# A change to a kernel

A Trainium2 kernel in raw Bass. Each change is traced through the code before it is run; then its result is given, and at the end why.

## The inputs

From the reference program:

~~~python
D_MODEL = 1024
BATCH = 1
SEQ = 1024
DEPTH = 1
N_MIXERS = 2
EPS = 1e-6
ATT_Q_HEADS = 16
ATT_KV_HEADS = 4
ATT_GROUP = ATT_Q_HEADS // ATT_KV_HEADS
ATT_HEAD_DIM = 64
WINDOW = 128
ATT_BLOCK = 128
REL_BUCKETS = 32
REL_MAX_DIST = 128
RET_HEADS = 4
RET_QK_DIM = D_MODEL // RET_HEADS
RET_V_DIM = 2 * RET_QK_DIM
RET_CHUNK = 128
ROPE_BASE = 10000.0
FFN_HIDDEN = -(-8 * D_MODEL // (3 * 256)) * 256
CHUNK = 64
N_MOD = 6
M_HEADS = 4
M_QK_DIM = 128
M_V_DIM = 256
M_QK_WIDTH = M_HEADS * M_QK_DIM
M_V_WIDTH = M_HEADS * M_V_DIM
CONV_WIDTH = 4
A_HEADS = 8
Q_LORA = 384
KV_LORA = 256
QK_NOPE = 128
QK_ROPE = 64
V_HEAD = 128
A_V_WIDTH = A_HEADS * V_HEAD
ROPE_THETA = 10000.0
Q_BLOCK = 128
N_BRANCHES = 2
IN_SIZES = (M_QK_WIDTH, M_QK_WIDTH, M_V_WIDTH, M_V_WIDTH, M_HEADS, M_HEADS,
            Q_LORA, KV_LORA, QK_ROPE, N_BRANCHES * D_MODEL)
D_IN = sum(IN_SIZES)
IN_SPLIT_POINTS = tuple(sum(IN_SIZES[:i + 1]) for i in range(len(IN_SIZES) - 1))
N_GROUPS = 4
def setup_inputs(seed=0):
    out = dict(first_inputs(seed))
    for name, value in second_inputs(seed + 1).items():
        if name != "x":
            out[name + "_2"] = value
    return out
def setup_inputs(seed=0):
    import zlib
    import numpy as np
    out = dict(_drawn_inputs(seed))
    spreads = {}
    factors = {'att_sink': 64.0,
     'mix_norm_pre': 3.931,
     'mix_norm_post': 2.864,
     'ffn_norm_pre': 2.675,
     'ffn_norm_post': 3.423,
     'mod_b_2': 3.458,
     'norm1_g_2': 8.0,
     'conv_b_2': 8.0,
     'igate_b_2': 64.0,
     'fgate_b_2': 7.545,
     'q_norm_g_2': 8.0,
     'kv_norm_g_2': 8.0,
     'w_uq_2': 3.751,
     'norm2_g_2': 5.39,
     'b_group_2': 7.762,
     'b_router_2': 8.0,
     'final_norm_g_2': 7.517}
    for name, (base, spread) in spreads.items():
        noise = np.random.default_rng([zlib.crc32(name.encode()), seed]).standard_normal(out[name].shape)
        drawn = base * np.exp(spread * noise) if base else spread * noise
        out[name] = __import__('jax').numpy.asarray(drawn.astype(out[name].dtype))
    for name, factor in factors.items():
        out[name] = (out[name] * factor).astype(out[name].dtype)
    return out
~~~

## The kernel

This version passes the check below. Parts that the changes do not touch are left out, as marked.

~~~python
from contextlib import ExitStack
import numpy as np
import concourse.bass as bass
from concourse import mybir
F32 = mybir.dt.float32
F32R = mybir.dt.float32r
I32 = mybir.dt.int32
U32 = mybir.dt.uint32
ACT = mybir.ActivationFunctionType
ALU = mybir.AluOpType
AX = mybir.AxisListType
P = 128
D = 1024
KD = D // P
S = 1024
# ... lines 16 to 23 left out
A_AT = X_AT + 32 * KIB
B_AT = A_AT + 64 * KIB
# ... lines 26 to 30 left out
class Chip:
    def __init__(self, nc, ctx):
        self.nc, self.sems = nc, []
        self.psum = ctx.enter_context(nc.psum_tensor("psum", [P, 8, HALF], F32))
        at = C_AT
        self.ones = self.place("ones", [P, P], F32, at)
        self.ident = self.place("ident", [P, P], F32, at + 512)
# ... lines 38 to 41 left out
        self.eps = self.place("eps", [P, 1], F32, at + 2176)
        self.x = self.place("x_res", [P, KD, S], F32, X_AT)
    def place(self, name, shape, dt, at):
        return self.nc.alloc_sbuf_tensor_at(name, shape, dt, offset=at)
    def sem(self, name):
# ... lines 47 to 52 stand in the diff
        self.nc.all_engine_barrier()
    def weights(self, name, kw, raw_at=None):
        at = W_AT if raw_at else W_AT + 8 * kw
        raw = self.place(name + "_w_raw", [P, 2, kw], F32, raw_at or W_AT)
# ... lines 57 to 62 stand in the diff
        self.chip, self.w_dram, self.cond_at, self.mod_at, self.COLS, self.slots = chip, w_dram, cond_at, mod_at, cols, slots
        if slots == 2:
            self.w = [chip.place(f"{name}_w{u}", [P, KD, cols], F32, at) for u, at in enumerate(places)]
        else:
            self.w = (chip.place(name + "_w0", [P, self.SPLIT, cols], F32, places[0]),
# ... lines 68 to 71 left out
    def on_sp(self, sp, j, u):
# ... lines 73 to 86 left out
    def on_dve(self, dve, j, u):
# ... lines 88 to 106 left out
    def turn(self, pe, t, slot):
        pe.wait_ge(self.summed, KD * t + KD + KD * self.slots)
        n = self.COLS // P
        for m in range(n):
            mm = pe.matmul(self.chip.psum[:, 4, ds(n * t + m)], self.acc[:, slot, m * P:(m + 1) * P], self.chip.ones[:, 0:1],
                           start=True, stop=True)
        mm.then_inc(self.turned, 1)
    def on_pe(self, pe, j, u):
# ... lines 115 to 128 left out
def rstd_steps(chip, name, width, n, bank, summed, out):
    nc = chip.nc
    root, done = (chip.sem(f"{name}_{s}") for s in ("root", "done"))
    sums = chip.psum[:, bank:bank + n // HALF, :].rearrange("p h t -> p (h t)")
    def on_dve(dve):
# ... lines 134 to 136 left out
    def on_act(act):
        act.wait_ge(summed, 1)
        nc.scalar.activation(out[:], sums, ACT.Sqrt, scale=1.0 / width, bias=chip.eps[:, 0:1]).then_inc(root, 1)
    return on_dve, on_act
def norm_modulate(chip, name, xs, n_k, n, load_x=None, update=None, gain=None, scale_col=None, shift_col=None,
                  hi=None, lo=None, store_x=None, whole=None, beside=None):
# ... lines 143 to 158 left out
    def full(k):
        return whole[:, k, :] if whole is not None else ring[k % 4][:]
# ... lines 161 to 167 left out
    def free_ring(engine, k):
        if whole is None and k >= 4:
            engine.wait_ge(q["hi"], k - 3)
            engine.wait_ge(q["lo"], k - 3)
    with nc.Block() as block:
        @block.sync
        def _(sp):
            if beside:
                beside[0](sp)
            if load_x is not None:
                for u in range(4):
                    sp.dma_start(xs[:, 2 * u:2 * u + 2, :], load_x[:, 2 * u:2 * u + 2, :]).then_inc(x_in[u], 16)
            if store_x is not None:
# ... lines 181 to 183 left out
        def _(pe):
            if update:
                for h in range(nh):
                    mm = nc.tensor.matmul(chip.psum[:, 2 + h, :], chip.ones[:], y_acc[:, h * HALF:(h + 1) * HALF], start=True, stop=True)
                mm.then_inc(y_summed, 1)
            if gain is None:
                return
            if beside:
                beside[1](pe)
            for i in range(pairs):
# ... lines 194 to 197 left out
                for h in range(nh):
                    mm = nc.tensor.matmul(chip.psum[:, h, :], chip.ones[:], ring[2 * i % 4][:, h * HALF:(h + 1) * HALF],
# ... lines 200 to 202 left out
        def _(act):
            if update:
                act1(act)
            if gain is None:
                return
            for k in range(n_k):
                if load_x is not None:
# ... lines 210 to 218 left out
            for k in range(n_k):
                if k % 2 == 0:
                    act.wait_ge(q["t"], k + 1)
                    free_ring(act, k)
                    if scale_col is not None:
# ... lines 224 to 227 left out
                if whole is None:
# ... lines 229 to 231 left out
        def _(dve):
            if gain is not None:
                if scale_col is not None:
# ... lines 235 to 256 left out
            if gain is None:
# ... lines 258 to 262 left out
            if beside:
                beside[2](dve)
            dve2(dve)
            dve.wait_ge(q["coef"], 1)
            for k in range(n_k + 2):
                if k < n_k:
# ... lines 269 to 272 left out
                    if k % 2 == 1:
                        dve.wait_ge(q["t"], n_t)
                        free_ring(dve, k)
                        if scale_col is not None:
                            nc.vector.tensor_scalar(full(k), tt[k % 4][:], coef[:, k:k + 1],
                                                    chip.mod[:, shift_col + k:shift_col + k + 1], ALU.mult, ALU.add).then_inc(q["full_d"], 1)
                        else:
                            nc.vector.tensor_scalar(full(k), tt[k % 4][:], coef[:, k:k + 1], None, ALU.mult).then_inc(q["full_d"], 1)
# ... lines 281 to 287 stand in the diff
    n_kc = n_k // chunks
    w_raw, w_hi, w_lo = chip.weights(name, n_kc * P, raw_at)
    w_in = [chip.sem(f"{name}_w_in{u}") for u in range(2)]
    hi_made, lo_made, used = chip.sem(name + "_w_hi_made"), chip.sem(name + "_w_lo_made"), chip.sem(name + "_used")
    first_lo = chip.sem(name + "_first_lo")
    per = 2 * chunks
    own_first = halves is not None and halves.splits and halves.pair
# ... lines 295 to 297 left out
    tail = chunks * (n_m - 2 * (n_pairs - 1))
    def pairs(engine, body, unroll=False):
        if unroll:
# ... lines 301 to 306 left out
    def tiles(engine, j, steps, work):
        for u in range(steps // chunks):
            work(engine, j, u, sums(u), used, chunks * (2 * j + u + 1) + 2)
    with nc.Block() as block:
        @block.sync
        def _(sp):
# ... lines 313 to 316 left out
            def body(j, is_last, steps):
                for v in range(steps):
# ... lines 319 to 322 left out
                    if on_sp and v % chunks == chunks - 1:
                        on_sp(sp, j, v // chunks)
            pairs(sp, body)
            if "sp" in end:
                end["sp"](sp)
        @block.scalar
        def _(act):
# ... lines 330 to 333 left out
            if halves and halves.splits:
                halves.on_act(act, lambda slot=0: split(slot, slot, 16))
            else:
                split(0, 0, 16)
                if halves:
                    halves.on_act(act)
            if "act" in start:
                start["act"](act)
            def body(j, is_last, steps):
                for v in range(steps):
                    if not (is_last and v == steps - 1) and not (own_first and isinstance(j, int) and j == 0 and v == 0):
                        split((v + 1) % 2, per * j + v + 1, 16 * (chunks * j + (v + 1) // 2 + 1))
                    if on_act and v % chunks == chunks - 1:
                        u = v // chunks
                        on_act(act, j, u, sums(u), used, chunks * (2 * j + u + 1) + 2)
            pairs(act, body, unroll)
            if "act" in end:
                end["act"](act)
        @block.gpsimd
        def _(pool):
            if "pool" in start:
                start["pool"](pool)
            def body(j, is_last, steps, first=False):
                for v in range(steps):
# ... lines 358 to 364 left out
                    if on_pool and v % chunks == chunks - 1:
                        u = v // chunks
                        on_pool(pool, j, u, sums(u), used, chunks * (2 * j + u + 1) + 2)
# ... lines 368 to 371 left out
            if "pool" in end:
                end["pool"](pool)
        @block.vector
        def _(dve):
# ... lines 376 to 378 left out
            if halves and halves.splits:
                halves.on_dve(dve, split_first)
            else:
                split_first()
                if halves:
                    halves.on_dve(dve)
            if "dve" in start:
                start["dve"](dve)
            if on_dve:
                pairs(dve, lambda j, is_last, steps: tiles(dve, j, steps, on_dve), unroll)
            if "dve" in end:
                end["dve"](dve)
# ... lines 391 to 396 stand in the diff
                for v in range(steps):
                    u, c = v // chunks, v % chunks
                    pe.wait_ge(lo_made, per * j + v + 3)
                    if c == 0:
                        banks_read(pe, j, u)
                    for k in range(n_kc):
                        for p3, (w, a) in enumerate(((w_hi, hi), (w_hi, lo), (w_lo, hi))):
                            if first:
                                halves.on_pe(pe, u, k, p3)
                            for h in range(nh):
                                mm = nc.tensor.matmul(chip.psum[:, 2 * u + h, :], w[:, v % 2, k * P:(k + 1) * P],
                                                      (a[u] if isinstance(a, tuple) else a)[:, c * n_kc + k, h * HALF:(h + 1) * HALF],
                                                      start=(c == 0 and k == 0 and p3 == 0),
                                                      stop=(c == chunks - 1 and k == n_kc - 1 and p3 == 2))
                    mm.then_inc(used, 1)
                    if on_pe and c == chunks - 1:
                        on_pe(pe, j, u)
            if own_first:
                halves.first_pair(pe, w_hi, w_lo, hi, lo, lo_made, used)
                for j in range(1, n_pairs):
                    body(j, j == n_pairs - 1, tail if j == n_pairs - 1 else per)
            elif halves:
# ... lines 419 to 422 left out
            else:
                pairs(pe, body, unroll)
            if "pe" in end:
                end["pe"](pe)
def tile_of(t, i):
    return t[:, ds(i), :].rearrange("p m t -> p (m t)")
def project(chip, name, w_dram, n_k, hi, lo, n, y, acc, post_gain, gate_col, chunks=1, raw_at=None, load_x=None, beside=None, halves=None,
            spill=None, other=None):
# ... lines 431 to 435 left out
    def start_sp(sp):
        if beside:
            beside.start_sp(sp)
    def start_pe(pe):
        if beside:
            beside.start_pe(pe)
    def end_dve(dve):
# ... lines 443 to 445 left out
        if beside:
            beside.end_dve(nc.vector)
    def end_pe(pe):
        if beside:
            beside.end_pe(pe)
    y_ring = [chip.place(f"{name}_y{u}", [P, n], F32, FREE_AT + (7 + 4 * u) * KIB) for u in range(2)] if spill is not None else None
    y_sent = [chip.sem(f"{name}_y_sent{u}") for u in range(2)]
    def end_act(act):
        if spill is not None:
            for u in range(2):
                act.wait_ge(y_sent[u], 16 * KD // 2)
    def on_pe(pe, j, u):
        if beside:
            beside.on_pe(pe, j, u)
        if other:
            other.on_pe(pe, 2 * j + u)
    def end_sp(sp):
        if load_x is not None:
            sp.dma_start(chip.x[:], load_x).then_inc(x_in, 16)
            sp.wait_ge(x_in, 16)
    def start_act(act):
        act.sem_inc(copied, 2)
        if gate_col is not None:
            act.wait_ge(coef_made, 1)
    def on_act(act, j, u, sums, used, done):
# ... lines 471 to 473 left out
        if gate_col is None:
            nc.scalar.copy(tile_of(y, 2 * j + u), sums).then_inc(copied, 1)
        elif spill is None:
# ... lines 477 to 483 left out
        if other:
            other.on_act(act, 2 * j + u)
    def start_dve(dve):
        if gate_col is not None:
# ... lines 488 to 490 left out
    def on_dve(dve, j, u, sums, used, done):
        if beside:
            beside.on_dve(nc.vector, j, u)
        dve.wait_ge(squared, 2 * j + u + 1)
        dve.wait_ge(added, 2 * j + u + 1)
        nc.vector.tensor_tensor(acc[:], acc[:], sq[1 - u][:], ALU.add).then_inc(added, 1)
        if other:
            other.on_dve(dve, 2 * j + u)
    gemm(chip, name, w_dram, KD, n_k, hi, lo, n, lambda pe, j, u: pe.wait_ge(copied, 2 * j + u + 1),
# ... lines 500 to 506 stand in the diff
    def __init__(self, chip, y, y_acc, gate_col, post_gain, gain, scale_col, shift_col, hi, lo):
        self.chip, self.y, self.y_acc, self.gate_col, self.post_gain = chip, y, y_acc, gate_col, post_gain
        self.gain, self.scale_col, self.shift_col, self.hi, self.lo = gain, scale_col, shift_col, hi, lo
        self.rstd_y = chip.place("fn_rstd_y", [P, 2, HALF], F32, FREE_AT + 4 * KIB)
        self.rstd = chip.place("fn_rstd", [P, HALF], F32, FREE_AT + 8 * KIB)
# ... lines 512 to 520 left out
        return self.chip.x[:, k, half * HALF:(half + 1) * HALF]
    def start_pe(self, pe):
        chip = self.chip
        for h in range(2):
            pe.matmul(chip.psum[:, 4 + h, :], chip.ones[:], self.y_acc[:, h * HALF:(h + 1) * HALF], start=True, stop=True)\
                .then_inc(self.y_summed, 1)
# ... lines 527 to 532 stand in the diff
            act.wait_ge(self.y_summed, h + 1)
            act.activation(self.rstd_y[:, h, :], chip.psum[:, 4 + h, :], ACT.Sqrt, scale=1.0 / D, bias=chip.eps[:, 0:1]).then_inc(self.y_root, 1)
        split_first()
        for k in range(KD):
            act.wait_ge(self.x_new, k + 1)
            if k >= 2:
# ... lines 539 to 563 left out
    def on_dve(self, dve, split_first):
# ... lines 565 to 590 left out
    def on_pe(self, pe, slot, k, part):
        if slot == 0 and part < 2:
            pe.wait_ge((self.hi_made, self.lo_made)[part], k + 1)
class SecondNorm:
    def __init__(self, chip, gain, scale_col, shift_col, out):
        self.chip, self.gain, self.scale_col, self.shift_col, self.out = chip, gain, scale_col, shift_col, out
# ... lines 597 to 602 left out
    def on_act(self, act, m):
# ... lines 604 to 609 left out
    def on_dve(self, dve, m):
# ... lines 611 to 632 left out
    def on_pe(self, pe, m):
        if m == 4:
            pe.wait_ge(self.added, 7)
            self.chip.nc.tensor.matmul(self.chip.psum[:, 5, :], self.chip.ones[:], self.out[:, 0, :], start=True, stop=True)\
                .then_inc(self.summed, 1)
class FirstUpdate:
    AT = 2
    def __init__(self, chip, acc, y_dram):
        self.chip, self.acc, self.y_dram = chip, acc, y_dram
        self.ring = [chip.place(f"fu_y{u}", [P, HALF], F32, FREE_AT + (5 + 4 * u) * KIB) for u in range(2)]
        self.t = chip.place("fu_t", [P, HALF], F32, FREE_AT + 7 * KIB)
        self.rstd = chip.place("fu_rstd", [P, HALF], F32, FREE_AT + 11 * KIB)
        self.summed, self.root, self.inverted, self.t_made, self.x_new = \
            (chip.sem("fu_" + s) for s in ("summed", "root", "inverted", "t_made", "x_new"))
# ... lines 647 to 652 stand in the diff
    def on_act(self, act, j):
        k = j - self.AT
        if 0 <= k < KD:
            if k >= 2:
                act.wait_ge(self.t_made, k - 1)
            act.dma_start(self.ring[k % 2][:], self.y_dram[k, :, :]).then_inc(self.y_in[k % 2], 16)
    def on_dve(self, dve, j):
# ... lines 660 to 672 left out
class NormInPlace:
    def __init__(self, chip, gain, scale_col, shift_col, x_dram):
        self.chip, self.gain, self.scale_col, self.shift_col, self.x_dram = chip, gain, scale_col, shift_col, x_dram
# ... lines 676 to 683 left out
    def on_act(self, act, m):
# ... lines 685 to 694 left out
    def on_dve(self, dve, m):
# ... lines 696 to 719 left out
    def on_pe(self, pe, m):
        if m == 4:
            pe.wait_ge(self.added, 7)
            self.chip.nc.tensor.matmul(self.chip.psum[:, 5, :], self.chip.ones[:], self.acc[:], start=True, stop=True)\
                .then_inc(self.summed, 1)
class LastNorm:
# ... lines 726 to 729 left out
        self.chip, self.y, self.y_acc, self.gain, self.scale_col, self.shift_col = chip, y, y_acc, gain, scale_col, shift_col
# ... lines 731 to 745 left out
    def first_pair(self, pe, w_hi, w_lo, hi, lo, w_lo_made, used):
        chip, mm_ = self.chip, self.chip.nc.tensor.matmul
        def products(u, k, h, start, stop, waits=None):
            for p3, (w, a) in enumerate(((w_hi, hi), (w_hi, lo), (w_lo, hi))):
                if waits is not None and p3 < 2:
# ... lines 751 to 754 left out
        def early(steps):
            for n in steps:
                pe.wait_ge(self.early_hi, n + 1)
                pe.wait_ge(self.early_lo, n + 1)
                for u in range(2):
# ... lines 760 to 765 stand in the diff
            mm_(chip.psum[:, 5, :], chip.ones[:], self.sq[k % 4][:], start=(k == 0), stop=(k == KD - 1)).then_inc(self.used, 1)
        early(range(2, KD))
        for u in range(2):
            for k in range(KD):
                mm = products(u, k, 1, k == 0, k == KD - 1, (self.hi_made, self.lo_made))
            mm.then_inc(used, 1)
    def on_act(self, act, split):
        chip = self.chip
# ... lines 774 to 801 left out
    def on_dve(self, dve, split_first):
        chip, v = self.chip, self.chip.nc.vector
# ... lines 804 to 838 left out
def ffn(chip, w_in_dram, w_out_dram, mod_w_dram, att_y, att_acc, y_dram, x_dram):
# ... lines 840 to 842 left out
    for half in range(2):
# ... lines 844 to 865 left out
        def on_act(act, j, u, sums, used, done):
# ... lines 867 to 870 left out
            elif half == 1:
                update.on_act(act, j)
# ... lines 873 to 877 left out
        def on_dve(dve, j, u, sums, used, done):
# ... lines 879 to 888 left out
            elif half == 1:
                update.on_dve(dve, j)
        gemm(chip, nm + "i", w_in_dram, 2 * KF, KD, h_hi, h_lo, HALF,
             lambda pe, j, u: pe.wait_ge((silu_made, gated_made)[u], j + 1),
             on_act=on_act, on_dve=on_dve, start={"act": start_act, "dve": start_dve, "pe": start_pe}, halves=first, unroll=half == 1)
        later = LaterModulation(chip, nm + "m", mod_w_dram[8 * half:8 * half + 8, :, :], KD, (6 + 3 * half) * KD,
                                (B_AT + 56 * KIB, A_AT + 27 * KIB))
        if half == 0:
            project(chip, "ff0o", w_out_dram, KF, g_hi, g_lo, HALF, None, acc0, chip.gains[:, 3, :], 40, chunks=2,
                    raw_at=A_AT + 16 * KIB, beside=later, spill=y_dram, other=SecondNorm(chip, chip.gains[:, 2, :], 32, 24, whole))
    acc1 = chip.place("ff1_yacc", [P, HALF], F32, FREE_AT + 14 * KIB)
    y = chip.place("ff1_y", [P, KD, HALF], F32, A_AT)
    project(chip, "ff1o", w_out_dram, KF, g_hi, g_lo, HALF, y, acc1, chip.gains[:, 3, :], 40, chunks=2, raw_at=A_AT + 16 * KIB,
            beside=later, other=NormInPlace(chip, chip.gains[:, 4, :], 56, 48, x_dram))
# ... lines 903 to 907 left out
def token_major(chip, pe, a_hi, a_lo, w_hi, w_lo, n_k, width, before, summed, bank=0):
    nc = chip.nc
    for n in range(NB):
        before(n)
        for k in range(n_k):
            for p3, (a, w) in enumerate(((a_hi, w_hi), (a_hi, w_lo), (a_lo, w_hi))):
                mm = nc.tensor.matmul(chip.psum[:, bank + n % 2, 0:width], a[:, k, n * P:(n + 1) * P],
# ... lines 915 to 937 left out
def opening(chip, A, h_hi, h_lo, v, bias, bias_table_dram, weights):
# ... lines 939 to 968 left out
    with nc.Block() as block:
# ... lines 970 to 998 left out
        def _(pool):
            nc.gpsimd.memset(chip.ones[:], 1.0).then_inc(q["made"], 1)
            nc.gpsimd.memset(chip.eps[:], EPS).then_inc(q["made"], 1)
            nc.gpsimd.memset(chip.ident[:], 0.0).then_inc(q["zeroed"], 1)
            pool.wait_ge(q["zeroed"], 1)
            nc.gpsimd.affine_select(out=chip.ident[:], in_=chip.ident[:], compare_op=ALU.not_equal,
# ... lines 1005 to 1011 left out
        def _(pe):
            pe.wait_ge(q["made"], 3)
            for i in range(KD // 2):
                pe.wait_ge(q["paired"], i + 1)
                for n in range(2):
                    mm = nc.tensor.matmul(chip.psum[:, n, :], chip.ones[:], half(ring[2 * i % 4], n),
# ... lines 1018 to 1025 left out
                for n in range(2):
                    mm = nc.tensor.matmul(chip.psum[0:1, 2 + n, :], chip.act_c[:, k:k + 1], half(w_sc[:, k, :], n),
                                          start=(k == 0), stop=(k == KD - 1))
            mm.then_inc(q["sc_rows"], 1)
            pe.wait_ge(q["sc_row"], 1)
            for m in range(KD):
# ... lines 1032 to 1042 stand in the diff
            for k in range(KD):
                pe.wait_ge(q["hi"], k + 1)
                pe.wait_ge(q["lo"], k + 1)
                for n in range(NB):
                    for p3, (a, w) in enumerate(((h_hi, v_hi), (h_hi, v_lo), (h_lo, v_hi))):
# ... lines 1048 to 1136 left out
def band_attention(chip, weights, sink_dram, h_hi, h_lo, bias, v, y):
# ... lines 1138 to 1164 left out
    with nc.Block() as block:
# ... lines 1166 to 1254 left out
        def _(pe):
# ... lines 1256 to 1262 left out
                                                  start=(k == 0 and p3 == 0), stop=(k == KD - 1 and p3 == 2))
                mm.then_inc(projected, 1)
            def body(g, more):
                pe.wait_ge(scaled, NU * g + 2)
                project_tile(g, 1)
# ... lines 1268 to 1273 stand in the diff
                        if p < 2:
                            pe.wait_ge(qk_ready, 3 * g + 2 + m)
                        pe.wait_ge(logits, NU * g + 2 * p + 2)
                        for i in range(2):
# ... lines 1278 to 1283 stand in the diff
                        i, nk = t % HPG, band(t // HPG)[1]
                        pe.wait_ge(probs, NU * g + t + 2)
                        pe.wait_ge(pt_made, NU * g + t + 1)
                        for c in range(nk):
                            mm = nc.tensor.transpose(chip.psum[:, 6 + t % 2, c * P:(c + 1) * P],
                                                     pr[:, i, 1 + c * P:1 + (c + 1) * P], chip.ident[:])
# ... lines 1290 to 1304 left out
                    if n >= 0 and p % 2 == 0:
                        pe.wait_ge(scaled, NU * g + HPG * n + HPG + 2)
                        pe.wait_ge(y_written, NB * g + n + 1)
                        for c in range(2):
                            mm = nc.tensor.transpose(chip.psum[:, 2 + n % 2, c * P:(c + 1) * P],
                                                     o_tm[:, n % 2, c * P:(c + 1) * P], chip.ident[:])
# ... lines 1311 to 1315 left out
class Halves:
    splits = False
    def __init__(self, chip, name, y, hi, lo, n_k, slot=0):
        self.nc, self.y, self.hi, self.lo, self.n_k, self.slot = chip.nc, y, hi, lo, n_k, slot
        self.hi_made, self.lo_made = chip.sem(name + "_hi_made"), chip.sem(name + "_lo_made")
    def on_act(self, act):
        for k in range(self.n_k):
            self.nc.scalar.copy(self.hi[:, k, :], self.y[:, k, :]).then_inc(self.hi_made, 1)
    def on_dve(self, dve):
# ... lines 1325 to 1328 left out
    def on_pe(self, pe, slot, k, part):
# ... lines 1330 to 1334 left out
def latents(chip, A, h_hi, h_lo, lat, ckv_hi, ckv_lo, key_hi, key_lo, table, sums, weights, halves):
    nc = chip.nc
    KEY, GATES, CQ = KV_K, KV_K + 1, KV_K + 2
    raw_at = B_AT + 40 * KIB
# ... lines 1339 to 1351 left out
    def on_act(act, j, u, sums, used, done):
# ... lines 1353 to 1367 left out
    def on_dve(dve, j, u, sums, used, done):
# ... lines 1369 to 1400 left out
    def on_pe(pe, j, u):
        m = 2 * j + u
        if m == KEY:
            pe.wait_ge(q["paired"], 1)
            for h in range(2):
                mm = nc.tensor.matmul(chip.psum[:, 4 + h, :], chip.ones[:], sq[0][:, h * HALF:(h + 1) * HALF], start=True, stop=True)
# ... lines 1407 to 1412 left out
    gemm(chip, "lat", A["w_lat"], N_LAT, KD, h_hi, h_lo, S, lambda pe, j, u: pe.wait_ge(q["copied"], 2 * j + u + 1),
         on_act=on_act, on_dve=on_dve, on_pe=on_pe, start={"act": start_act},
         raw_at=raw_at, halves=halves, unroll=True)
# ... lines 1416 to 1441 left out
def latent_attention(chip, weights, cq_raw, cq_sums, cq, ckv, table, key, y):
# ... lines 1443 to 1472 left out
    with nc.Block() as block:
# ... lines 1474 to 1609 left out
        def _(pe):
# ... lines 1611 to 1624 left out
            def turn_o(h, b):
                pe.wait_ge(scaled, NB * h + b + 3)
                pe.wait_ge(y_written, NB * h + b + 2)
                nc.tensor.transpose(chip.psum[:, 7, (b % 2) * P:(b % 2 + 1) * P], o_tm[:, b % 2, :],
                                    chip.ident[:]).then_inc(o_turned, 1)
            def body(h, first, more):
                for u in range(NB + 4):
# ... lines 1632 to 1647 left out
                    if 0 <= t < NB:
# ... lines 1649 to 1652 left out
                        for c in range(t + 1):
                            mm = nc.tensor.transpose(chip.psum[:, 4 + c // 4, (c % 4) * P:(c % 4 + 1) * P],
                                                     pr[:, t % 2, c * P:(c + 1) * P], chip.ident[:])
# ... lines 1656 to 1677 left out
            for i in range(2 * NB):
# ... lines 1679 to 1687 left out
                if i == 1:
                    for part in range(2):
                        for n in range(2):
                            mm = nc.tensor.matmul(chip.psum[:, 4 + n, :], chip.ones[:], cq_sums[part][:, n * HALF:(n + 1) * HALF],
# ... lines 1692 to 1701 left out
class GateRows:
    ONE, LI, F, T, B, G, M = range(7)
    def __init__(self, chip, gates, bias_dram, rows_dram, g_cols):
        self.chip, self.gates, self.bias_dram, self.rows_dram, self.g_cols = chip, gates, bias_dram, rows_dram, g_cols
# ... lines 1706 to 1714 left out
    def on_act(self, act, j, u):
# ... lines 1716 to 1737 left out
    def on_dve(self, dve, j, u):
# ... lines 1739 to 1757 left out
    def end_pe(self, pe):
        n = XH * NB
        pe.wait_ge(self.g_in, 16)
        pe.transpose(self.chip.psum[:, 7, 0:n], self.g_blocks[:], self.chip.ident[0:n, 0:n]).then_inc(self.g_turned, 1)
# ... lines 1762 to 1764 left out
def mlstm(chip, w_dram, wv_dram, conv_dram, rows_dram, g_cols, h_hi, h_lo, y, sums_dram):
# ... lines 1766 to 1810 left out
    with nc.Block() as block:
# ... lines 1812 to 1916 left out
        def _(dve):
# ... lines 1918 to 1948 left out
            with dve.Fori(0, XH) as h:
# ... lines 1950 to 1976 left out
                        nc.vector.tensor_tensor(wsum[:, c, t0:t0 + w], wsum[:, c, t0:t0 + w], wt[:, u % 2, 0:w],
                                                ALU.add).then_inc(s_["added"], 1)
                    if 4 <= u < 4 + len(FINISH):
                        FINISH[u - 4](h, 0)
                for finish in FINISH:
# ... lines 1982 to 1987 stand in the diff
                    for k in range(KD):
                        for p3, (w, a) in enumerate(((w_hi, h_hi), (w_hi, h_lo), (w_lo, h_hi))):
                            for s in range(2):
                                mm = nc.tensor.matmul(chip.psum[:, 2 * (m % 2) + s, :], w[:, m % 2, k * P:(k + 1) * P],
                                                      a[:, k, s * HALF:(s + 1) * HALF],
# ... lines 1993 to 1999 left out
                token_major(chip, pe, h_hi, h_lo, v_hi, v_lo, KD, VW,
                            lambda n: pe.wait_ge(s_["v_ready"], NB * h + n - 1) if n >= 2 else None, s_["v_summed"], bank=4)
# ... lines 2002 to 2007 left out
                for u in range(NU + 1):
# ... lines 2009 to 2015 left out
                    if u >= 1:
# ... lines 2017 to 2020 left out
                        for i in range(XV):
                            mm = nc.tensor.matmul(chip.psum[:, 2 + 3 * c + i, t0:t0 + w], v[:, j, i * P:(i + 1) * P],
                                                  wt[:, x % 2, 0:w], start=(j == 0), stop=(j == 4 * c + 3))
                        mm.then_inc(s_["applied"], 1)
                        if j == 4 * c + 3:
# ... lines 2026 to 2031 stand in the diff
    mix = chip.place(name + "_mix", [P, 2, S], F32, FREE_AT + 4 * KIB)
    part = chip.place(name + "_part", [P, S], F32, FREE_AT + 12 * KIB)
    th_made, mixed, part_in, stored, added = (chip.sem(f"{name}_{x}") for x in ("th_made", "mixed", "part_in", "stored", "added"))
    def on_act(act, j, u, sums, used, done):
        if u == 0:
# ... lines 2037 to 2046 left out
        if beside:
            beside.on_act(act, j, u)
    def on_dve(dve, j, u, sums, used, done):
# ... lines 2050 to 2061 left out
        if beside:
            beside.on_dve(dve, j, u)
    def end_dve(dve):
        if beside:
            beside.end_dve(dve)
    def end_pe(pe):
        if beside:
            beside.end_pe(nc.tensor)
    def start_dve(dve):
        if beside:
            beside.start_dve(nc.vector)
# ... lines 2073 to 2077 left out
    def start_sp(sp):
        if beside:
            beside.start_sp(sp)
        if not last:
            sp.sem_inc(stored, 16)
    def end_sp(sp):
        if not last:
            sp.wait_ge(stored, 16 * (KD + 1))
# ... lines 2086 to 2092 stand in the diff
    acc = chip.place("go_acc", [P, S], F32, FREE_AT + 4 * KIB)
    sq = [chip.place(f"go_sq{u}", [P, S], F32, FREE_AT + (8 + 4 * u) * KIB) for u in range(2)]
    halved, added, squared, summed = (chip.sem("go_" + x) for x in ("halved", "added", "squared", "summed"))
    x_in = [chip.sem(f"go_x_in{u}") for u in range(2)]
    def start_sp(sp):
        for u in range(2):
            sp.sem_inc(x_in[u], 16)
    def on_sp(sp, j, u):
        m = 2 * j + u
        sp.wait_ge(halves.lo_made, m + 1)
# ... lines 2103 to 2106 left out
    def on_act(act, j, u, sums, used, done):
# ... lines 2108 to 2116 left out
    def on_dve(dve, j, u, sums, used, done):
        dve.wait_ge(used, done)
        dve.wait_ge(x_in[u], 16 * j + 32)
        nc.vector.scalar_tensor_tensor(tile_of(chip.x, 2 * j + u), sums, coef[:, ds(2 * j + u)], tile_of(chip.x, 2 * j + u),
                                       ALU.mult, ALU.add).then_inc(added, 1)
        dve.wait_ge(squared, 2 * j + u + 1)
# ... lines 2123 to 2129 stand in the diff
N_MORE = (TOPK * S - NE) // P
N_BLK = NE + N_MORE
N_OUT = G + NE
FAR = 1000.0
def norm_route(chip, gain, scale_col, shift_col, wr_dram, br_dram, h, h_tm_dram, x_tm, slot_w, more_rows, token_ids,
# ... lines 2135 to 2153 left out
    both = chip.place("ro_both", [P, TOPK, NB, NE], F32, FREE_AT + 9 * KIB)
# ... lines 2155 to 2182 left out
    with nc.Block() as block:
# ... lines 2184 to 2225 left out
        def _(pe):
            def turn(t):
# ... lines 2228 to 2230 left out
                for k in range(KD):
                    mm = nc.tensor.transpose(chip.psum[:, 4 + 2 * (t % 2) + k // 4, (k % 4) * P:(k % 4 + 1) * P],
                                             src[:, k, i * P:(i + 1) * P], chip.ident[:])
                mm.then_inc(q["turned"], 1)
            for n in range(2):
                nc.tensor.matmul(chip.psum[:, n, :], chip.ones[:], half(squares[0], n), start=True, stop=False)
                nc.tensor.matmul(chip.psum[:, n, :], chip.ones[:], half(squares[1], n), start=False, stop=True)\
                    .then_inc(q["summed"], 1)
            pe.wait_ge(q["diag_made"], 1)
            for n in range(2):
                mm = nc.tensor.matmul(chip.psum[:, 2 + n, :], chip.ones[:], diag[:, 4 * n:4 * n + 4, :].rearrange("p k t -> p (k t)"),
# ... lines 2242 to 2254 left out
            for i in range(NB):
                mm = nc.tensor.transpose(chip.psum[:, 0, i * N_OUT:(i + 1) * N_OUT], lgt[:, i * P:(i + 1) * P],
                                         chip.ident[0:N_OUT, 0:N_OUT])
# ... lines 2258 to 2265 left out
            nc.tensor.matmul(chip.psum[:, 1, 0:NB * NE], chip.ones[:], o32[:, 3, :, :].rearrange("p t e -> p (t e)"),
                             start=False, stop=True)
            nc.tensor.matmul(chip.psum[:, 2, 0:NE], chip.ones[:], csum[:, :, NB - 1], start=True, stop=True)\
# ... lines 2269 to 2279 left out
        def _(act):
# ... lines 2281 to 2291 left out
            nc.scalar.activation(warm[:], chip.ones[:, 0:1], ACT.Sqrt)
# ... lines 2293 to 2316 left out
        def _(dve):
# ... lines 2318 to 2324 left out
            v.tensor_tensor(diag, chip.ident[:].rearrange("p (o t) -> p o t", o=1).broadcast_to([P, KD, P]),
# ... lines 2326 to 2368 left out
            v.tensor_tensor(o32[:, 3, :, :], csum[:].rearrange("p e t -> p t e"), m, ALU.subtract).then_inc(q["before"], 1)
# ... lines 2370 to 2380 left out
            link(v.tensor_tensor_scan(c32[:, 2, :], chip.ones[:, 0:NE], c32[:, 0, :], 0.0,
# ... lines 2382 to 2428 left out
        for _ in range(2):
# ... lines 2430 to 2468 left out
def experts_programs(chip, raw, xg, h_tm_dram, sums_dram, more_rows, token_ids, slot_w, weights, in_blk, of_blk, combine):
# ... lines 2470 to 2505 left out
    def on_sp(sp, route):
# ... lines 2507 to 2515 left out
        combine.on_sp(sp)
    def on_pool(pool):
# ... lines 2518 to 2538 left out
                raw.load_more_d(nc.gpsimd, i + 2, more_rows[:, n:n + 1])
            if i >= 1:
                store(i - 1)
        store(LAST)
        pool.wait_ge(stored[0], 16 * ((N_BLK + 1) // 2))
# ... lines 2544 to 2549 stand in the diff
            if i >= 1:
                pe.wait_ge(q["x_lo_made"], i)
            for k in range(KD):
                mm = nc.tensor.transpose(chip.psum[:, 2 + k // 4, (k % 4) * P:(k % 4 + 1) * P], xg[i % 3][:, k * P:(k + 1) * P],
                                         chip.ident[:])
            mm.then_inc(q["x_turned"], 1)
# ... lines 2556 to 2582 left out
        def turn_a(i):
            pe.wait_ge(q["a_made"], i + 1)
            for n in range(DC):
                mm = nc.tensor.transpose(psum_a(i)[:, n * P:(n + 1) * P], a_tm[:, n * P:(n + 1) * P], chip.ident[:])
# ... lines 2587 to 2602 left out
    def on_act(act):
# ... lines 2604 to 2656 left out
        combine.on_act(act)
    def on_dve(dve, t_stored):
# ... lines 2659 to 2707 left out
        combine.on_dve(dve)
    return {"sp": on_sp, "pool": on_pool, "pe": on_pe, "act": on_act, "dve": on_dve}
class Combine:
    def __init__(self, chip, x_tm, gate_r, sums_dram, final_dram, out_dram):
        self.chip, self.x_tm, self.gate_r, self.sums_dram, self.final_dram, self.out_dram = \
# ... lines 2713 to 2726 left out
    def on_sp(self, sp):
# ... lines 2728 to 2735 left out
    def on_act(self, act):
        nc, st = self.chip.nc, self.st
        nc.scalar.activation(self.warm[:], self.chip.ones[:, 0:1], ACT.Sqrt)
# ... lines 2739 to 2746 left out
    def on_dve(self, dve):
# ... lines 2748 to 2772 left out
def two_blocks(nc, A):
    with ExitStack() as ctx:
        chip = Chip(nc, ctx)
# ... lines 2776 to 2778 left out
        part = nc.dram_tensor("merged_part", [KD, P, S], F32).ap()
        decay_rows = nc.dram_tensor("decay_rows", [3, XH, S], F32).ap()
        h_tm = nc.dram_tensor("h_token_major", [S, D], F32).ap()
        sums = nc.dram_tensor("expert_sums", [S, D], F32).ap()
# ... lines 2783 to 2796 left out
        project(chip, "wo", A["wo"], KD, att_s[0], att_s[1], S, y, y_acc, None, None, load_x=x_view,
                beside=LaterModulation(chip, "wom", A["mod_w1"], 0, 2 * KD, (A_AT, A_AT + 16 * KIB), cols=512, slots=2),
                halves=Halves(chip, "band_s", att, att_s[0], att_s[1], KD))
# ... lines 2800 to 2818 left out
        merge(chip, "ga", A["w_merge_a"], h, branch_s, None, part, last=False,
              halves=Halves(chip, "la_s", branch, branch_s[0], branch_s[1], KD, slot=1),
              beside=GateRows(chip, lat[:, 0, :], A["gate_bias"], decay_rows, g_cols))
        mlstm(chip, A["w_ml"], A["w_mlv"], A["conv"], decay_rows, g_cols, h[0], h[1], branch, sums)
        merged = chip.place("merged", [P, KD, S], F32, X_AT)
        merge(chip, "gm", A["w_merge_m"], h, branch_s, merged, part, last=True,
              halves=Halves(chip, "ml_s", branch, branch_s[0], branch_s[1], KD, slot=1))
        merged_s = pair("merged_s", A_AT)
        squares = gated_output(chip, A["w_out"], merged_s[0], merged_s[1], 64, x_mid,
                     halves=Halves(chip, "me_s", merged, merged_s[0], merged_s[1], KD))
# ... lines 2829 to 2845 left out
def layouts(I):
    def feature_tiles(w, chunks=1):
        n_k, n_m = w.shape[0] // P // chunks, w.shape[1] // P
        return w.reshape(chunks, n_k, P, n_m, P).transpose(3, 0, 2, 1, 4).reshape(n_m * chunks, P, n_k * P)
# ... lines 2850 to 2894 left out
    return {
# ... lines 2896 to 2904 left out
        "wo": feature_tiles(I["att_w_o"][0]),
# ... lines 2906 to 2933 left out
~~~

## The check

Each version is built for the chip and then run in the instruction-level simulator with its race detector on. The run must end, and the outputs must be finite and agree with the reference within bounds. A version can fail by a data race, a semaphore race, a deadlock, NaN or inf, wrong values, a read of memory that it has not written, or a refusal by the build. The simulator fills memory that was never written with NaN and refuses most reads of bytes that still belong to an earlier tile.

## Change 1, to the kernel above

~~~diff
--- before.py
+++ after.py
@@ -47,6 +47,9 @@
         s = self.nc.alloc_semaphore(name=name)
         self.sems.append(s)
         return s
+    def keep_busy(self, n, bank=7):
+        for _ in range(n):
+            self.nc.tensor.matmul(self.psum[:, bank, 0:P], self.ident[:], self.ones[:], start=True, stop=True)
     def renew_semaphores(self):
         self.nc.clear_and_free_semaphores(self.sems)
         self.sems = []
@@ -57,6 +60,7 @@
         hi = self.place(name + "_w_hi", [P, 2, kw], F32R, at)
         lo = self.place(name + "_w_lo", [P, 2, kw], F32R, at + 8 * kw)
         return raw, hi, lo
+BUSY = {"wo": 22, "ga": 20, "gm": 22, "go": 24, "ml": 38, "ml_end": 32}
 class LaterModulation:
     TILES, SPLIT = 8, 5
     def __init__(self, chip, name, w_dram, cond_at, mod_at, places, cols=384, slots=1):
@@ -281,7 +285,7 @@
                 if whole is None and 2 <= k and k - 2 < n_k:
                     make_lo(nc.vector, k - 2)
 def gemm(chip, name, w_dram, n_m, n_k, hi, lo, n, banks_read, on_act=None, on_dve=None, on_pool=None,
-         on_sp=None, on_pe=None, start=None, end=None, chunks=1, raw_at=None, halves=None, unroll=False):
+         on_sp=None, on_pe=None, start=None, end=None, chunks=1, raw_at=None, halves=None, unroll=False, busy=0):
     nc = chip.nc
     start, end = start or {}, end or {}
     nh = n // HALF
@@ -391,6 +395,7 @@
         @block.tensor
         def _(pe):
             pe.sem_inc(used, 2)
+            chip.keep_busy(busy)
             if "pe" in start:
                 start["pe"](pe)
             def body(j, is_last, steps, first=False):
@@ -500,7 +505,7 @@
          on_act=on_act, on_dve=on_dve, on_sp=beside and beside.on_sp, on_pe=on_pe,
          start={"act": start_act, "dve": start_dve, "sp": start_sp, "pe": start_pe},
          end={"sp": end_sp, "dve": end_dve, "pe": end_pe, "act": end_act},
-         chunks=chunks, raw_at=raw_at, halves=halves, unroll=other is not None)
+         chunks=chunks, raw_at=raw_at, halves=halves, busy=BUSY.get(name, 0), unroll=other is not None)
 class FirstNorm:
     splits = True
     pair = False
@@ -527,6 +532,7 @@
         for k in range(KD):
             pe.wait_ge(self.squared, k + 1)
             pe.matmul(chip.psum[:, 6, :], chip.ones[:], self.sq[k % 2][:], start=(k == 0), stop=(k == KD - 1)).then_inc(self.used, 1)
+        chip.keep_busy(28)
     def on_act(self, act, split_first):
         chip = self.chip
         for h in range(2):
@@ -647,6 +653,7 @@
         self.y_in = [chip.sem(f"fu_y_in{u}") for u in range(2)]
     def start_pe(self, pe):
         self.chip.nc.tensor.matmul(self.chip.psum[:, 4, :], self.chip.ones[:], self.acc[:], start=True, stop=True).then_inc(self.summed, 1)
+        self.chip.keep_busy(14)
     def start_act(self, act):
         act.wait_ge(self.summed, 1)
         act.activation(self.rstd[:], self.chip.psum[:, 4, :], ACT.Sqrt, scale=1.0 / D, bias=self.chip.eps[:, 0:1]).then_inc(self.root, 1)
@@ -760,6 +767,7 @@
                     pe.wait_ge(w_lo_made, u + 3)
                     products(u, self.FIRST[n], 0, n == 0, n == KD - 1)
         mm_(chip.psum[:, 4, :], chip.ones[:], self.y_acc[:], start=True, stop=True).then_inc(self.y_summed, 1)
+        chip.keep_busy(20)
         early(range(0, 2))
         for k in range(KD):
             pe.wait_ge(self.squared, k + 1)
@@ -1032,11 +1040,13 @@
                 mm = nc.tensor.matmul(chip.psum[:, 5, SC + m:SC + m + 1], sc_row[0:1, m * P:(m + 1) * P], chip.ones[0:1, 0:1],
                                       start=True, stop=True)
             mm.then_inc(q["sc_turned"], 1)
+            chip.keep_busy(54)
             pe.wait_ge(q["sh_summed"], KD)
             for m in range(KD):
                 mm = nc.tensor.matmul(chip.psum[:, 6, SH + m:SH + m + 1], acc[:, m * P:(m + 1) * P], chip.ones[:, 0:1],
                                       start=True, stop=True)
             mm.then_inc(q["sh_turned"], 1)
+            chip.keep_busy(16)
             pe.wait_ge(q["v_lo"], 1)
             pe.wait_ge(q["tabled"], 1)
             pe.wait_ge(q["mod"], 2)
@@ -1268,6 +1278,8 @@
                 pe.wait_ge(y_written, NB * g + 2)
                 project_tile(g, 2)
                 for p in range(NP + 3):
+                    if p == 0:
+                        chip.keep_busy(6)
                     if p < NP:
                         n, m = divmod(p, 2)
                         b0, nk, _ = band(n)
@@ -1278,6 +1290,8 @@
                             rows = slice(i * DH, (i + 1) * DH)
                             nc.tensor.matmul(chip.psum[:, 4 + i, 0:nk * P], q[rows, m, n * P:(n + 1) * P],
                                              kd[rows, b0 * P:(b0 + nk) * P], start=True, stop=True).then_inc(scored, 1)
+                    if p == 0:
+                        chip.keep_busy(5)
                     for t in (2 * p - 2, 2 * p - 1):
                         if not 0 <= t < NU:
                             continue
@@ -1982,6 +1996,7 @@
                     finish(h, 1)
         @block.tensor
         def _(pe):
+            chip.keep_busy(BUSY["ml"])
             with pe.Fori(0, XH) as h:
                 def project_tile(m):
                     pe.wait_ge(s_["lo_made"], NT * h + m + 2)
@@ -2026,6 +2041,7 @@
                             pe.wait_ge(s_["added"], NU * h + x + 1)
                             nc.tensor.matmul(chip.psum[:, 2 + 3 * c + XV, :], chip.ones[:], wsum[:, c, :],
                                              start=True, stop=True).then_inc(s_["totalled"], 1)
+            chip.keep_busy(BUSY["ml_end"], bank=0)
 def merge(chip, name, w_dram, h, branch, out, part_dram, last, halves, beside=None):
     nc = chip.nc
     th = chip.place(name + "_th", [P, S], F32, FREE_AT)
@@ -2086,7 +2102,7 @@
     gemm(chip, name, w_dram, 2 * KD, KD, (h[0], branch[0]), (h[1], branch[1]), S,
          lambda pe, j, u: pe.wait_ge((th_made, mixed)[u], j + 1), on_act=on_act, on_dve=on_dve,
          start={"act": start_act, "dve": start_dve, "sp": start_sp}, end={"sp": end_sp, "dve": end_dve, "pe": end_pe},
-         halves=halves, unroll=beside is not None)
+         halves=halves, busy=BUSY.get(name, 0), unroll=beside is not None)
 def gated_output(chip, w_dram, hi, lo, gate_col, load_x, halves):
     nc = chip.nc
     coef = chip.place("go_coef", [P, KD], F32, FREE_AT)
@@ -2123,7 +2139,7 @@
         dve.wait_ge(summed, 2 * j + u + 1)
         nc.vector.tensor_tensor(acc[:], acc[:], sq[1 - u][:], ALU.add).then_inc(summed, 1)
     gemm(chip, "go", w_dram, KD, KD, hi, lo, S, lambda pe, j, u: pe.wait_ge(added, 2 * j + u + 1),
-         on_act=on_act, on_dve=on_dve, on_sp=on_sp, start={"act": start_act, "dve": start_dve, "sp": start_sp}, halves=halves)
+         on_act=on_act, on_dve=on_dve, on_sp=on_sp, start={"act": start_act, "dve": start_dve, "sp": start_sp}, halves=halves, busy=BUSY["go"])
     return acc, sq[1]
 G, EPG, TOPK, DE = 4, 8, 2, 256
 NE = G * EPG
@@ -2544,6 +2560,7 @@
         pool.wait_ge(stored[1], 16 * (N_BLK // 2))
         pool.sem_inc(combine.ready, 1)
     def on_pe(pe, route):
+        chip.keep_busy(48)
         pe.wait_ge(route["copied"], 2 * NB)
         def turn_x(i):
             pe.wait_ge(x_in[i % 3], 16 * (i // 3 + 1))
~~~

### Trace

1. The diff, in order.
   - `keep_busy(n, bank=7)`: n matmuls of `ident` by `ones` into `psum[:, bank, 0:128]`, with start and stop, no wait and no increment.
   - `BUSY`: counts only.
   - `gemm`: parameter `busy`, calls after `sem_inc(used, 2)`; `project`, `merge` and `gated_output` pass it.
   - `FirstNorm.start_pe`: 28 in bank 7.
   - `FirstUpdate.start_pe`: 14 in bank 7.
   - `first_pair`: 20 in bank 7.
   - `opening`: 54 and 16 in bank 7.
   - `band_attention`: 6 and 5 in bank 7 at `p == 0`.
   - `mlstm`: 38 in bank 7 before the loop, 32 in bank 0 after it.
   - `on_pe` of the experts: 48 in bank 7 before `pe.wait_ge(route["copied"], 2 * NB)`.

2. Operands. `ident` and `ones` are both F32 [128, 128] in SBUF, and the output is 128 fp32 columns, 512 bytes, inside one 2 KiB bank. That is a legal PSUM target. In `opening` the PE has `pe.wait_ge(q["made"], 3)`: memsets of `ones` and `eps` give two increments, and the third belongs to the identity, whose last line is left out. Both helpers in `opening` come after that wait. Later uses read constants already used by the passing transposes. No unwritten read is shown.

3. Semaphores. The helper increments nothing and waits for nothing, so no count such as `used` (seeded with 2) shifts. No wait cycle can arise. What remains is the PSUM bank: per the Trainium skill's PSUM page, a TensorE write and another engine's access on one bank and quadrant collide, even at different columns. So each site needs every earlier reader of its bank finished.

4. `gemm` start. With n = S the products fill banks `2 * u + h`, 0 to 3; with n = HALF they fill 0 and 2. `LaterModulation` uses bank 4, the printed second norms use bank 5. `GateRows.end_pe` transposes into bank 7, after all of the "ga" work on the same queue. MATMULs complete in program order, so the 20 fillers land before that transpose. Nothing printed reads bank 7 at "wo", "gm" or "go" start.

5. Norm sites. `FirstNorm.start_pe` uses 4, 5 and 6; its 28 fillers go to 7. `FirstUpdate` uses 4. `first_pair` uses products in 0 to 3 and sums in 4 and 5. Each filler has its own bank among the printed users, and an accumulation in bank 6 is not touched by a start in bank 7, since the zero region is one bank.

6. `opening`. Printed banks before the fillers are 0, 1, 2, 3, 5 and, next, 6. The v products come later and wait on `tabled`, which may protect a bank holding the bias table. Does bank 7 hold it? Lines 1018 to 1025 and the table's program are left out. This stays an open risk and carries no finding.

7. `band_attention`. Transposed probabilities go to bank `6 + t % 2`, so odd t uses 7. For group 0 the fillers run at p = 0, where t = -2 and -1 are skipped. At p = 1, t = 0 and 1 follow on the same queue. In a middle group, could the copy of t = 31 still be reading bank 7? Before the p loop the PE waits `scaled >= NU * g + 2` and `y_written >= NB * g + 2`. With g = 1 these cover the tail of the previous group, whose outputs need the copied probabilities. The last group has the same shape. The collision question closes on those waits, as far as the omitted lines show.

8. `mlstm`. The opening 38 fillers precede every use of bank 7 in the block. At the end, totals go to `2 + 3 * c + XV`: with XV = 2, banks 4 and 7. Bank 7 is then read by another engine, and the ending fillers choose bank 0. Bank 0 is a projection bank (`2 * (m % 2) + s`) and probably a score bank; the last `applied` product needs `wt`, made from the scores, and the last total waits `added`. No outstanding reader of bank 0 is printed.

9. Experts. The turning code of `norm_route` writes `psum[:, 4 + 2 * (t % 2) + k // 4, ...]`. For t = 0: k 0 to 3 use bank 4, k 4 to 7 use bank 5. For a middle odd turn, t = 7: banks 6 and 7. For the last, t = 15: banks 6 and 7 again. The guard value `2 * NB` = 16 matches sixteen turns, the last being t = 15. Its evacuation is what the sixteenth `copied` reports.

10. Does anything order that evacuation before the 48 fillers? The old first line of `on_pe` was `pe.wait_ge(route["copied"], 2 * NB)`. The new line stands in front:
    `chip.keep_busy(48)`
    `pe.wait_ge(route["copied"], 2 * NB)`
    The argument `route` ties this program to the routing's own semaphores, so it continues the routing's queue without renewed semaphores; a block-end barrier would make the wait superfluous. The `turned` increment tells the copier to begin reading banks 6 and 7. PE program order orders only PE writes, not the reader. The fillers therefore start in bank 7, columns 0 to 127, where transposed k = 4 of turn 15 lies.

11. Could another PE wait give the order? Turns two apart share banks, so a reuse guard inside `turn` covers turn 13, not turn 15. The later printed products, into banks 0, 1 and 2, wait on routing data; whether they follow turn 15 and whether their producer also made the copies is in left-out lines. An order would need such a chain. The existence of the explicit 16 as the first wait indicates that the printed design relied on it. The wait no longer stands before the first bank 7 write.

12. Weighing. Most sites close: bank 7 is unused, or earlier waits cover its reader. `opening` is unresolved for want of lines. The experts site is the strong one: a PE write into bank 7 precedes the only printed wait for the last reader of that bank. The forecast is an unordered PSUM access, with wrong token rows as a consequence only if the race were not reported first. The remaining doubt is an unseen chain that already finishes the sixteenth copy.

Verdict before the run: it fails with a data race (chance of passing: 38 in 100).

### Result

The version failed with a data race.

~~~text
PsumBankConflict: PSUM bank conflict (core 0): Activation READ(psum) and the earlier PE WRITE(psum) both use PSUM bank 7, partitions 0-31, and nothing orders them: the earlier instruction is PE instruction #11232 and engine Activation is only synchronized with PE instructions through #11215.
Prior Instruction I-14299 :  PE Matmult out=[dt.float32@psum_set+3584:[[4096, 128], [1, 128]]] in=[dt.float32@ones_49_set:[[128, 128], [1, 128]], dt.float32@ident_50_set:[[128, 128], [1, 128]]] start_tensor_calc=True stop_tensor_calc=True tile_size=(128, 128) tile_position=(0, 0) 
Current Instruction I-17173 : ACT TensorCopy wait:S[ro_t_stored1]>=48 out=[dt.float32@ro_tm_13347_set+1024:[[2048, 128], [1, 1024]]] in=[dt.float32@psum_set+3072:[[4096, 128], [1, 1024]]]  update:S[ro_copied]++1
~~~

## Trying a fix

Step 10 found it: PE #11232, writing `psum_set+3584` (bank 7), is a filler of `keep_busy(48)`; Activation's 1024-column read from 3072 spans banks 6 and 7, knows PE through #11215, and updates `ro_copied`. The fillers must follow the existing wait for 16 copies.

~~~diff
--- before.py
+++ after.py
@@ -2561,6 +2561,6 @@
         pool.sem_inc(combine.ready, 1)
     def on_pe(pe, route):
+        pe.wait_ge(route["copied"], 2 * NB)
         chip.keep_busy(48)
-        pe.wait_ge(route["copied"], 2 * NB)
         def turn_x(i):
             pe.wait_ge(x_in[i % 3], 16 * (i // 3 + 1))
~~~

The wait counts the copies themselves, so all sixteen reads are finished before the first filler writes bank 7. Expert writes follow on the PE queue, and no count changes. The fillers still run ahead of the wait on `x_in`. The other sites come earlier in the kernel and raised no report before this one. The remaining risk is another bank 7 reader in left-out routing lines, or a later fault now exposed; both look small. Chance of passing: 91 in 100.

The patched version passed the check.

The run confirms that the moved fillers raise no report under the simulator; the patched version was not run on a chip. The patch cures the fault: it adds no wait, and all 48 matmuls stay. They no longer overlap the wait for the routing's copies, so that part of the idle time is left unfilled. They still precede the expert programs' transposes.

## Why change 1 failed

The deciding rule comes from the Trainium skill's PSUM page: TensorE and another engine must not access one bank and quadrant at once, so they need an order between them. Before the change, the wait for sixteen `copied` stood first in the expert program and kept its writes behind the routing's reads. A chip could be harmed too: a filler that lands before the copy reads overwrites the k = 4 block of turn 15, and one that overlaps the copy in time raises `PSUM_COLLISION`, mostly with wrong reads.

The trace in hindsight. Steps 9 and 10 decided the case, and both hold: 2 × 8 = 16 turns, the odd ones in banks 6 and 7, and fillers ahead of the only printed wait for those reads. The failing run settles the doubt of steps 11 and 12, since no unseen chain finished the copy first.

Step 11's reuse guard inside `turn`, step 2's third `made` increment, step 7's claim about the previous group's tail and step 8's reader of bank 0 rested on left-out lines. The open doubt of step 6 about bank 7 in `opening` is not settled by the failing run's message, but the patched version keeps that site and passed the simulator.

To carry over. When matmuls are added to a PE program, check that a wait, a chain of waits or a block-end barrier orders them against every other engine's access to their PSUM bank and quadrant. PE program order does not make them wait for another engine's read.
